# A change to a kernel

A Trainium2 kernel in raw Bass. Each change is traced through the code before it is run; then its result is given, and at the end why.

## The inputs

From the reference program:

~~~python
D_MODEL = 1024
BATCH = 1
SEQ = 256
DEPTH = 2
N_MIXERS = 2
N_CONV_LAYERS = (DEPTH + 1) // 2
N_ATTN_LAYERS = DEPTH // 2
D_FF = 2816
CONV_WIDTH = 31
N_HEADS = 16
HEAD_DIM = D_MODEL // N_HEADS
D_ATTN = N_HEADS * HEAD_DIM
BLOCK_Q = 128
RMS_EPS = 1e-6
LN_EPS = 1e-5
_first_inputs = first_inputs
_narrow_inputs = first_inputs
DEPTH_2 = 1
MLA_HEADS = 8
MLA_NOPE = 128
MLA_ROPE = 64
MLA_V = 128
Q_LORA = 384
KV_LORA = 256
MOBA_HEADS = 8
MOBA_HD = 128
MOBA_BLOCK = 256
MOBA_TOPK = 3
MOBA_QCHUNK = 32
Q_BLOCK = 128
CONV_W = 3
ROPE_THETA = 10000.0
EPS = 1e-6
NEG = -1e30
N_BRANCH = 2
OFF_QLAT = 0
OFF_KVLAT = OFF_QLAT + Q_LORA
OFF_KPE = OFF_KVLAT + KV_LORA
OFF_MOBA = OFF_KPE + MLA_ROPE
OFF_GATE = OFF_MOBA + 3 * MOBA_HEADS * MOBA_HD
IN_COLS = OFF_GATE + N_BRANCH * D_MODEL
F32 = jnp.float32
DEPTH_3 = 1
ATT_HEADS = 8
ATT_HEAD_DIM = 64
ATT_QK_WIDTH = ATT_HEADS * 2 * ATT_HEAD_DIM
ATT_V_WIDTH = ATT_HEADS * 2 * ATT_HEAD_DIM
SSD_EXPAND = 2
SSD_HEAD_DIM = 64
def setup_inputs(seed=0):
    out = dict(first_inputs(seed))
    for name, value in second_inputs(seed + 1).items():
        if name != "x":
            out[name + "_2"] = value
    for name, value in third_inputs(seed + 2).items():
        if name != "x":
            out[name + "_3"] = value
    return out
def setup_inputs(seed=0):
    import zlib
    import numpy as np
    out = dict(_drawn_inputs(seed))
    spreads = {}
    factors = {'attn_norm_2': 8.0,
     'b_gate_2': 8.0,
     'q_norm_2': 8.0,
     'w_uq_2': 8.0,
     'kv_norm_2': 8.0,
     'w_o_mla_2': 2.685,
     'w_o_moba_2': 2.929,
     'ffn_norm_2': 8.0,
     'conv_b_2': 8.0,
     'conv_b_3': 3.359,
     'ssd_norm_w_3': 3.728,
     'lambda_q1_3': 3.079,
     'lambda_k1_3': 3.336,
     'lambda_q2_3': 3.204,
     'lambda_k2_3': 5.418,
     'subln_w_3': 8.0,
     'norm_ffn_w_3': 2.777,
     'b_group_router_3': 5.216,
     'b_expert_router_3': 8.0,
     'final_norm_w_3': 2.75}
    for name, (base, spread) in spreads.items():
        noise = np.random.default_rng([zlib.crc32(name.encode()), seed]).standard_normal(out[name].shape)
        drawn = base * np.exp(spread * noise) if base else spread * noise
        out[name] = jnp.asarray(drawn.astype(out[name].dtype))
    for name, factor in factors.items():
        out[name] = (out[name] * factor).astype(out[name].dtype)
    return out
~~~

## The kernel

This version passes the check below. Parts that the changes do not touch are left out, as marked.

~~~python
from contextlib import ExitStack
import numpy as np
import concourse.bass as bass
from concourse import mybir
P = 128
T = 2
S = T * P
DM = 1024
KC = DM // P
FF = 2816
FC = FF // P
NSLOT = 4
# ... lines 13 to 16 left out
NEXP, HID = 64, 512
SLOTS = 64
# ... lines 19 to 23 left out
ACT, ALU, AX = mybir.ActivationFunctionType, mybir.AluOpType, mybir.AxisListType.X
def constant_columns():
    r = np.arange(P)
    ident = np.eye(P)
    lt = (r[:, None] < r[None, :]).astype(np.float32)
# ... lines 29 to 85 left out
class Chain:
    def __init__(self, eng, sem):
        self.eng, self.sem = eng, sem
        self.count = {}
        self.loop = None
# ... lines 91 to 93 left out
        sem = done if done is not None else self.sem
# ... lines 95 to 102 left out
    def mark(self, ins):
        ins.then_inc(self.sem, 1)
        self.count[self.sem.name] = self.count.get(self.sem.name, 0) + 1
# ... lines 106 to 115 left out
class Core:
    def __init__(self, nc, ctx, arg):
        self.nc, self.ctx, self.arg = nc, ctx, arg
        sb, ps = self.sb, self.ps = self._sbuf, self._psum
        self.xT = sb("xT", [P, KC, S])
        self.hR = sb("hR", [P, KC, S])
        self.hT = sb("hT", [P, KC, S])
        self.rstd = sb("rstd", [P, S])
        self.both = sb("both", [P, 2 * S])
# ... lines 125 to 127 left out
        self.big = sb("big", [P, 24, S])
        self.xn = self.big[:, 0:KC, :].rearrange("p (t c) n -> p t (c n)", t=T)
        self.gains = sb("gains", [P, 2 * KC])
        self.par = sb("par", [P, N_PARAM])
        self.row = sb("row", [P, N_ROW])
        self.con = sb("con", [P, CONST_ARRAY.shape[1]])
        self.wk = sb("wk", [P, 9216])
        self.ss = sb("ss", [P, 16])
        self.bank = ps("bank", [P, 8, 512])
# ... lines 137 to 141 left out
        self.par_loaded = self.sem("par_loaded")
        self.row_loaded = self.sem("row_loaded")
        self.pos_loaded = self.sem("pos_loaded")
        self.x_done = self.sem("x_done")
# ... lines 146 to 153 left out
    def sem(self, name):
        return self.ctx.enter_context(self.nc.semaphore(name))
    def c(self, name):
        a, b = CONST[name]
        return self.con[:, a:b]
# ... lines 159 to 170 left out
def rows_of(w, c0, n, k0=0, k=None):
    rows = w[k0 * P:(k0 + k) * P, c0:c0 + n] if k else w[:, c0:c0 + n]
    return rows.rearrange("(a p) n -> p a n", p=P)
class Stage:
    TOTAL = {}
# ... lines 176 to 181 stand in the diff
        self.base = {}
        self.name_sems(self.shared_sem)
        self.u0 = k.take_units(self.UNITS)
# ... lines 185 to 193 left out
    def at(self, sem, value):
        return value + self.base[sem.name]
# ... lines 196 to 207 left out
    def pe(self, pe):
        pass
# ... lines 210 to 215 left out
class Setup(Stage):
    fence = False
    def name_sems(self, sem):
        self.turned = sem("turned")
    def __init__(self, k, name):
        super().__init__(k, name)
        k.x_turn += 1
        self.x = k.wk[:, 0:T * DM].rearrange("p (t n) -> p t n", t=T)
# ... lines 224 to 227 left out
    def act(self, act, chain):
        k = self.k
        act.dma_start(k.par[:, :], k.arg["params"]).then_inc(k.par_loaded, 16)
        act.dma_start(k.row[:, :], k.arg["rows"].to_broadcast([P, N_ROW])).then_inc(k.row_loaded, 16)
        act.dma_start(k.pos[:, :], k.arg["positions_3"].to_broadcast([P, S])).then_inc(k.pos_loaded, 16)
    def pe(self, pe):
        k, nc = self.k, self.k.nc
        pe.wait_ge(k.x_loaded, 16)
        pe.wait_ge(k.con_loaded, 16)
        for b in range(4):
            for c in (2 * b, 2 * b + 1):
                for t in range(T):
                    last = nc.tensor.transpose(k.bank[:, 4 + b, (c % 2) * S + t * P:(c % 2) * S + (t + 1) * P],
                                               self.x[:, t, c * P:(c + 1) * P], k.c("ident"))
            last.then_inc(self.turned, 1)
    def dve(self, dve, chain):
        k, nc = self.k, self.k.nc
# ... lines 245 to 251 stand in the diff
    return ap.rearrange("p (a n) -> p a n", a=2)
def over(row, n):
    return row.rearrange("p (a n) -> p a n", a=1).to_broadcast([P, n, S])
# ... lines 255 to 261 left out
class Norm(Stage):
    KIND = "Norm"
    TOTAL = {"h_ready": 4, "sq_ready": 4, "acc_ready": 1, "sum_ready": 1, "mean_ready": 1, "root_ready": 1, "rstd_ready": 1}
    def name_sems(self, sem):
        self.h_ready = sem("h_ready")
        self.sq_ready = sem("sq_ready")
        self.acc_ready = sem("acc_ready")
# ... lines 269 to 274 left out
    def __init__(self, k, name, gain, scaled=False, column=False):
        self.TOTAL = {**self.TOTAL, "t_ready": 4 * scaled, "col_ready": int(column)}
        super().__init__(k, name)
        self.gain, self.scaled, self.fence = gain, scaled, False
        self.x0 = 4 * (k.x_turn - 1)
    def sq(self, b):
        return self.k.hT[:, 2 * b:2 * b + 2, :]
    def g(self, c):
        return self.k.p(self.gain[0], self.gain[1] + c)
    def act(self, act, chain):
        k, nc = self.k, self.k.nc
        for b in range(4):
            act.wait_ge(k.x_done, self.x0 + b + 1)
# ... lines 288 to 307 stand in the diff
        chain(nc.vector.reciprocal(k.rstd[:, :], k.rstd[:, :]), self.rstd_ready)
        if self.scaled:
            dve.wait_ge(self.h_ready, self.at(self.h_ready, 4))
# ... lines 311 to 315 left out
    def h_waits(self, pe, c):
        if c % 2 == 0:
            pe.wait_ge(self.h_ready, self.at(self.h_ready, c // 2 + 1))
# ... lines 319 to 322 left out
            last = nc.tensor.matmul(k.bank[:, 7, t:t + 1], self.factor()[0:1, t * P:(t + 1) * P], k.c("ones")[0:1, 0:1],
                                    start=True, stop=True)
# ... lines 325 to 328 left out
    def sum(self, pe):
        k, nc = self.k, self.k.nc
        pe.wait_ge(self.acc_ready, self.at(self.acc_ready, 1))
        for c in range(2):
            last = nc.tensor.matmul(k.bank[:, 4, 0:S], k.c("ones"), self.sq(0)[:, c, :], start=c == 0, stop=c == 1)
        last.then_inc(self.sum_ready, 1)
class FinalThenNorm(Norm):
    TOTAL = {"h_ready": 4, "sq_ready": 8, "acc_ready": 1, "sum_ready": 1, "mean_ready": 1, "root_ready": 1, "rstd_ready": 1}
    def __init__(self, k, name, final, gains, column=False):
        super().__init__(k, name, None, True, column)
        self.final, self.gains = final, gains
    def g(self, c):
        return self.k.gains[:, self.gains + c:self.gains + c + 1]
    def factor(self):
        return self.k.both[:, 0:S]
    def fsq(self, b):
        return self.k.big[:, 2 * b:2 * b + 2, :]
    def act(self, act, chain):
        k, nc = self.k, self.k.nc
        for b in range(4):
            act.wait_ge(k.x_done, self.x0 + b + 1)
            nc.scalar.activation(self.sq(b), k.xT[:, 2 * b:2 * b + 2, :], ACT.Square).then_inc(self.sq_ready, 1)
            for c in range(2):
                last = nc.scalar.activation(self.fsq(b)[:, c, :], k.xT[:, 2 * b + c, :], ACT.Square,
                                            scale=k.p(self.final, 2 * b + c))
# ... lines 354 to 371 stand in the diff
        chain(v.tensor_scalar(second, first, EPS6, None, ALU.mult))
        chain(v.scalar_tensor_tensor(second, k.bank[:, 5, 0:S], 1.0 / DM, second, ALU.mult, ALU.add), self.mean_ready)
        dve.wait_ge(self.root_ready, self.at(self.root_ready, 1))
        chain(v.reciprocal(second, second), self.rstd_ready)
    def finish(self, dve, chain):
        k, v = self.k, self.k.nc.vector
        second, first = k.both[:, 0:S], k.both[:, S:2 * S]
        dve.wait_ge(self.h_ready, self.at(self.h_ready, 4))
# ... lines 380 to 386 left out
    def sum(self, pe):
        k, nc = self.k, self.k.nc
        pe.wait_ge(self.acc_ready, self.at(self.acc_ready, 1))
        for bank, of in ((5, self.fsq(0)), (4, self.sq(0))):
            for c in range(2):
                last = nc.tensor.matmul(k.bank[:, bank, 0:S], k.c("ones"), of[:, c, :], start=c == 0, stop=c == 1)
        last.then_inc(self.sum_ready, 1)
class TokenNorm(Norm):
    TOTAL = {"h_ready": 4, "sq_ready": 4, "acc_ready": 1, "sum_ready": 1, "mean_ready": 1, "root_ready": 1, "rstd_ready": 1}
# ... lines 396 to 404 stand in the diff
    def pe(self, pe):
        k, nc = self.k, self.k.nc
        for b in range(4):
            pe.wait_ge(k.x_done, self.x0 + b + 1)
            for t in range(T):
                for c in (2 * b, 2 * b + 1):
# ... lines 411 to 416 stand in the diff
                last = nc.tensor.matmul(k.bank[:, 4, t:t + 1], self.sq(0)[:, c, t * P:(t + 1) * P], k.c("ones")[:, 0:1],
                                        start=c == 0, stop=c == 1)
        last.then_inc(self.sum_ready, 1)
    def act(self, act, chain):
        k, nc = self.k, self.k.nc
        for b in range(4):
            act.wait_ge(k.x_done, self.x0 + b + 1)
            nc.scalar.activation(self.sq(b), k.xT[:, 2 * b:2 * b + 2, :], ACT.Square).then_inc(self.sq_ready, 1)
# ... lines 425 to 453 stand in the diff
        self.squared = sem("squared")
        self.var_ready = sem("var_ready")
        self.root_ready = sem("root_ready")
    def __init__(self, k, name, row):
        super().__init__(k, name)
        self.row = row
# ... lines 460 to 475 left out
class GatedUp(Stage):
    UNITS = FC // 2
    TOTAL = {"up_ready": FC // 2, "scaled": FC, "gate_ready": FC, "hid_done": FC}
    fence = False
# ... lines 480 to 484 left out
    def __init__(self, k, name, norm, w):
        super().__init__(k, name)
        self.norm, self.w = norm, w
# ... lines 488 to 497 left out
    def pe(self, pe):
        k, nc = self.k, self.k.nc
        norm = self.norm
        for n in range(FC):
            j, m = n // 2, n % 2
            if m == 0:
                pe.wait_ge(self.loaded(j), self.loads(j))
            w = k.slot(self.slot_of(j), 0, KC, 512)
            if self.at(self.scaled, n - 3) > 0:
                pe.wait_ge(self.scaled, self.at(self.scaled, n - 3))
            for c in range(KC):
                if n == 0 and c % 2 == 0:
                    pe.wait_ge(norm.h_ready, norm.at(norm.h_ready, c // 2 + 1))
                for h in range(2):
                    last = nc.tensor.matmul(k.bank[:, n % 4, h * S:(h + 1) * S], w[:, c, h * 256 + m * P:h * 256 + (m + 1) * P],
                                            k.hR[:, c, :], start=c == 0 and h == 0, stop=c == KC - 1, skip_group_check=True)
            last.then_inc(k.w_used if m else self.up_ready, 1)
            if n == 0:
                norm.sum(pe)
# ... lines 517 to 532 left out
        norm = self.norm
# ... lines 534 to 544 left out
class ConvUp(GatedUp):
    PAD = S + 2
# ... lines 547 to 557 left out
    def acc(self, n, h):
# ... lines 559 to 572 left out
    def dve(self, dve, chain):
        k, nc = self.k, self.k.nc
        norm = self.norm
# ... lines 576 to 581 left out
        for n in range(FC):
# ... lines 583 to 585 left out
            for tap in (2, 1, 0):
                for h in range(2):
                    acc, src = self.acc(n, h), self.padded(n)[:, h, tap:tap + S]
# ... lines 589 to 596 left out
class Project(Stage):
    TOTAL = {"out_ready": 3}
    fence = False
    def name_sems(self, sem):
        self.out_ready = sem("out_ready")
    def __init__(self, k, name, src, chunks, w, scale=1.0, bias=None, by=None):
        self.UNITS = -(-chunks // 4)
        super().__init__(k, name)
        self.src, self.chunks, self.w, self.scale, self.bias, self.by = src, chunks, w, scale, bias, by
        self.x0 = 4 * k.x_turn
        k.x_turn += 1
    def sp(self, sp):
        for j in range(self.UNITS):
            n = min(4, self.chunks - 4 * j)
            sp.wait_ge(self.k.w_used, self.freed(j))
            sp.dma_start(self.k.slot(self.slot_of(j), 0, n, DM), rows_of(self.w, 0, DM, 4 * j, n)).then_inc(self.loaded(j), UNIT_INC)
    def pe(self, pe):
        k, nc = self.k, self.k.nc
        def one(j, c, o):
            w = k.slot(self.slot_of(j), 0, min(4, self.chunks - 4 * j), DM)
            n = 4 * j + c
            return nc.tensor.matmul(k.bank[:, 4 + o // 2, (o % 2) * S:(o % 2 + 1) * S], w[:, c, o * P:(o + 1) * P],
                                    self.src[:, n, :], start=n == 0 and o % 2 == 0, stop=n == self.chunks - 1,
                                    skip_group_check=True)
        end = self.UNITS - 1
# ... lines 622 to 629 left out
        pe.wait_ge(self.loaded(end), self.loads(end))
# ... lines 631 to 638 left out
    def dve(self, dve, chain):
        k, nc = self.k, self.k.nc
        if self.bias:
            dve.wait_ge(k.x_done, self.x0)
# ... lines 643 to 645 left out
        for b in range(4):
            if b < 3:
                dve.wait_ge(self.out_ready, self.at(self.out_ready, b + 1))
            else:
# ... lines 650 to 655 stand in the diff
    W = S + 30
# ... lines 657 to 660 left out
    fence = False
    def __init__(self, k, name, norm):
        super().__init__(k, name)
        self.norm = norm
# ... lines 665 to 706 left out
        norm = self.norm
# ... lines 708 to 727 left out
        for c, taps, bank in ((6, range(self.TAPS), 4), (7, range(self.TAPS), 5),
                              (5, range(self.TAPS - self.SHARED, self.TAPS), 6)):
# ... lines 730 to 749 left out
    def act(self, act, chain):
        k, nc = self.k, self.k.nc
        def diags(a, b):
            for n in range(a, b):
# ... lines 754 to 758 left out
                nc.scalar.activation(self.diag(n), k.c("ident"), ACT.Copy,
                                     scale=k.p("conv_w_dw", j * KC + c)).then_inc(self.diag_ready, 1)
# ... lines 761 to 791 left out
    def dve(self, dve, chain):
# ... lines 793 to 803 left out
        def tap(c, j):
# ... lines 805 to 807 left out
            else:
                dve.wait_ge(self.tap_done, tapped[c])
                ins = nc.vector.scalar_tensor_tensor(acc, self.shifted(c, j), w, acc, ALU.mult, ALU.add)
# ... lines 811 to 844 left out
class Heads(Stage):
    G = 8
    UNITS = 8
    QT, KT, V = 0, 512, 1024
    FREE = 1536
    def __init__(self, k, name, norm, h, w, q0, k0, v0):
        super().__init__(k, name)
        self.w, self.cols = w, (q0, k0, v0)
        self.norm, self.h = norm, h
# ... lines 854 to 870 left out
        sem, count = self.qk_free(g)
# ... lines 872 to 890 left out
        norm = self.norm
# ... lines 892 to 947 left out
                nc.tensor.matmul(k.bank[:, 4 + h, P:S], k.c("ones"), l1[:, h, S:TRI], start=False, stop=True,
                                 skip_group_check=True)
# ... lines 950 to 1087 left out
            last = nc.tensor.transpose(k.bank[:, 5, n * P:(n + 1) * P], w[:, n * P:(n + 1) * P], k.c("ident"))
# ... lines 1089 to 1136 left out
        for q, cols in ((0, slice(0, P)), (1, slice(P, TRI))):
# ... lines 1138 to 1146 left out
    fence = False
    def __init__(self, k, name, norm, h, w, q0, k0, v0, comp, scale, half, cos, sin, out):
        super().__init__(k, name, norm, h, w, q0, k0, v0)
        self.COMP, self.SCALE, self.half, self.cos, self.sin, self.OUT = comp, scale, half, cos, sin, out
    def qk_free(self, g):
        return self.rope_done, self.at(self.rope_done, g)
    def project(self, pe, g):
        self.project_qk(pe, g)
        if g == 0 and self.h is self.k.hR:
            self.norm.sum(pe)
        self.project_v(pe, g)
        if g == 0 and self.h is self.k.hR:
            self.norm.column(pe)
# ... lines 1160 to 1182 left out
    fence = False
    def __init__(self, k, name, parts, fill, late, lat=None):
        super().__init__(k, name)
        self.heads = [(part, g) for part in parts for g in range(part.G)]
        self.fill, self.late, self.lat = fill, late, lat
    def pe(self, pe):
        part, g = self.heads[0]
# ... lines 1190 to 1195 left out
        for n, (part, g) in enumerate(self.heads):
# ... lines 1197 to 1207 left out
        part, g = self.heads[0]
# ... lines 1209 to 1211 left out
        for n, (part, g) in enumerate(self.heads):
# ... lines 1213 to 1218 left out
        part, g = self.heads[0]
# ... lines 1220 to 1222 left out
        for n, (part, g) in enumerate(self.heads):
# ... lines 1224 to 1230 left out
class Latent(Stage):
    UNITS = 2
    NQ, NKV = 3, 2
    LAT, SQ, VAR, INV, T1 = 5120, 6656, 7936, 8448, 8960
    fence = False
    KIND, TOTAL = "Rms", {"taken": 4, "squared": 1, "sum_ready": 1, "var_ready": 1, "root_ready": 1}
    def __init__(self, k, name, norm):
        super().__init__(k, name)
        self.norm = norm
# ... lines 1240 to 1251 left out
        for dst, src in parts:
# ... lines 1253 to 1255 left out
        for dst, src in parts:
# ... lines 1257 to 1259 left out
    def sq(self, c, n=1):
        return self.k.wk[:, self.SQ + c * S:self.SQ + (c + n) * S]
    def row(self, base, n=2):
        return self.k.wk[:, base:base + n * S]
    def pe(self, pe):
        k, nc = self.k, self.k.nc
        for c in range(6):
            j, m = c // 4, (64 if c == 5 else P)
            if c % 4 == 0:
                pe.wait_ge(self.loaded(j), self.loads(j))
            w = k.slot(self.slot_of(j), 0, KC, 512 if j == 0 else 192)
            for q in range(KC):
                if c == 0:
                    self.norm.h_waits(pe, q)
                last = nc.tensor.matmul(k.bank[0:m, c // 2, (c % 2) * S:(c % 2 + 1) * S], w[:, q, (c % 4) * P:(c % 4) * P + m],
                                        k.hR[:, q, :], start=q == 0, stop=q == KC - 1)
            if c % 2:
                last.then_inc(self.lat_ready if c == 1 else k.w_used, 1)
            if c == 0:
                self.norm.sum(pe)
# ... lines 1280 to 1284 left out
                last = nc.tensor.matmul(k.bank[:, 7, o:o + S], k.c("ones"), self.sq(a + c), start=c == 0, stop=c == n - 1)
# ... lines 1286 to 1332 left out
class Mla(Softmax):
    UNITS = 4
# ... lines 1335 to 1337 left out
    fence = False
# ... lines 1339 to 1341 left out
    def __init__(self, k, name, lat):
        Stage.__init__(self, k, name)
        self.lat, self.h = lat, None
# ... lines 1345 to 1389 left out
        for cols, qs, n in ((slice(0, P), slice(0, P), P), (slice(P, TRI), slice(P, S), S)):
# ... lines 1391 to 1411 left out
    fence = False
# ... lines 1413 to 1415 left out
    def __init__(self, k, name, ya, wa, yb, wb, w_in, ga, gb, bias, heads=None):
        self.heads = heads
        self.per = 1 if yb.shape[1] == KC else 2
        self.UNITS = KC * self.per
        super().__init__(k, name)
        self.ya, self.wa, self.yb, self.wb, self.w_in, self.ga, self.gb, self.bias = ya, wa, yb, wb, w_in, ga, gb, bias
# ... lines 1422 to 1439 left out
        half, src, w, col = self.parts(c)[u][n]
# ... lines 1441 to 1449 left out
    def pe(self, pe):
        k = self.k
        if self.heads:
            pe.wait_ge(self.heads.o_taken, self.heads.at(self.heads.o_taken, self.heads.G))
        for c in range(KC):
            if c >= 2:
                pe.wait_ge(self.merged, self.at(self.merged, c - 1))
            for u, parts in enumerate(self.parts(c)):
                j = c * self.per + u
                if c or u:
                    pe.wait_ge(self.loaded(j), self.loads(j))
                for n in range(0 if c or u else 2, len(parts)):
                    last = self.part(c, u, n)
                last.then_inc(k.w_used, 1)
# ... lines 1464 to 1482 left out
    fence = False
# ... lines 1484 to 1514 left out
        src = ang
        for part in self.TWO_PI:
# ... lines 1517 to 1525 left out
    fence = False
    def __init__(self, k, name, norm):
        super().__init__(k, name)
        self.norm = norm
# ... lines 1530 to 1536 left out
    fence = False
# ... lines 1538 to 1545 left out
    def __init__(self, k, name, heads):
        super().__init__(k, name)
        self.heads = heads
# ... lines 1549 to 1566 left out
                last = nc.tensor.matmul(k.bank[:, 3, n:n + 1], k.big[:, h, t * P:(t + 1) * P], k.c("ones")[:, 0:1],
                                        start=True, stop=True)
# ... lines 1569 to 1596 left out
class StepSizes(Stage):
    UNITS = 1
    SCRATCH = 8448
    fence = False
# ... lines 1601 to 1606 left out
    def __init__(self, k, name, norm):
        super().__init__(k, name)
        self.norm = norm
# ... lines 1610 to 1614 left out
        for dst, src in parts:
            sp.dma_start(dst, src).then_inc(self.loaded(0), UNIT_INC // len(parts))
    def project(self, pe):
        k, nc = self.k, self.k.nc
        pe.wait_ge(self.loaded(0), self.loads(0))
        pe.wait_ge(self.norm.t_ready, self.norm.at(self.norm.t_ready, 4))
        w = k.slot(self.slot_of(0), 0, KC, 32)
        for t in range(T):
            for c in range(KC):
                last = nc.tensor.matmul(k.bank[:, 7, t * 32:(t + 1) * 32], k.hT[:, c, t * P:(t + 1) * P], w[:, c, :],
                                        start=c == 0, stop=c == KC - 1)
        last.then_inc(k.w_used, 1)
# ... lines 1627 to 1630 left out
        nc.tensor.matmul(k.bank[:, 7, 128:160], k.c("ones"), k.sd[:, 2, :], start=True, stop=True).then_inc(self.cum_ready, 1)
# ... lines 1632 to 1635 left out
        chain(nc.scalar.activation(self.scratch(128, 64), self.scratch(64, 64), ACT.Exp, scale=-1.0))
        chain(nc.scalar.activation(self.scratch(128, 64), self.scratch(128, 64), ACT.Ln, bias=1.0), self.log_ready)
# ... lines 1638 to 1659 left out
class Ssd(Stage):
    G, R, D = 8, 4, 64
    UNITS = 16
    PADW = S + 3
    def __init__(self, k, name, sub, dt):
        super().__init__(k, name)
        self.sub, self.dt, self.fill = sub, dt, None
    PAD, CV, SV, SEG, XT, XDT, XW, CB, ZS, TMP, Y = 0, 1036, 2060, 3084, 4108, 4620, 5132, 5388, 5772, 6284, 7308
# ... lines 1668 to 1675 left out
        self.turned = sem("turned")
# ... lines 1677 to 1783 left out
    def act(self, act, chain):
# ... lines 1785 to 1803 left out
        def take_yt(g):
            act.wait_ge(self.yt_ready, g + 1)
            for ch in range(2):
                last = nc.scalar.activation(k.big[:, 2 * g + ch, :], k.bank[:, 4, ch * S:(ch + 1) * S], ACT.Copy,
                                            scale=k.p("ssd_norm_w_3", 2 * g + ch))
# ... lines 1809 to 1840 left out
    def dve(self, dve, chain):
        k, nc = self.k, self.k.nc
        pad = self.w4(self.PAD, 4 * self.PADW).rearrange("p (a n) -> p a n", a=4)
        def conv(g):
# ... lines 1845 to 1847 left out
            for j in (3, 2, 1, 0):
                for n in range(4):
                    c, acc = self.conv_chunk(g, n), self.w4(self.CV + n * S, S)
# ... lines 1851 to 1859 left out
        def per_head(cols, g, t=T):
# ... lines 1861 to 1868 left out
        for g in range(self.G):
# ... lines 1870 to 1906 left out
            chain(nc.vector.reciprocal(k.ss[:, 6:8], k.ss[:, 4:6]))
            for t in range(T):
                last = nc.vector.tensor_scalar(y[:, t * S:(t + 1) * S], y[:, t * S:(t + 1) * S], k.ss[:, 6 + t:7 + t], None, ALU.mult)
# ... lines 1910 to 1917 stand in the diff
        self.exp_in = sem("exp_in")
        self.exp_out = sem("exp_out")
        self.rows_taken = sem("rows_taken")
        self.eid_ready = sem("eid_ready")
    def sp(self, sp):
        s = self.slot_of(0)
        parts = [(self.k.slot(s, 0, KC, 72)[:, :, 0:8], rows_of(self.k.arg["w_group_router_3"][0], 0, 8)),
                          (self.k.slot(s, 0, KC, 72)[:, :, 8:72], rows_of(self.k.arg["w_expert_router_3"][0], 0, 64))]
# ... lines 1926 to 1960 stand in the diff
        sm, wk = k.small, k.wk
        def tt(out, a, b, op, done=None):
            chain(v.tensor_tensor(out, a, b, op), done)
        def cols(a, n):
            return sm[:, a:a + n]
# ... lines 1966 to 1969 left out
        def first_max(src, n, mx, oh, scr):
# ... lines 1971 to 1973 left out
            chain(v.tensor_reduce(cols(30, 2), scr, AX, ALU.min))
            tt(oh, scr, bc(cols(30, 2), n), ALU.is_equal)
        dve.wait_ge(self.k.w_used, self.used(0))
# ... lines 1977 to 1983 stand in the diff
        tt(gl, gl, bg, ALU.add)
        tt(el, el, be, ALU.add)
# ... lines 1986 to 1994 left out
        scr = wk[:, 400:528].rearrange("p (t n) -> p t n", t=T)
        first_max(el, 64, cols(6, 2), k.oh[:, 0, :, :], scr)
        chain(v.scalar_tensor_tensor(el, k.oh[:, 0, :, :], -3e30, el, ALU.mult, ALU.add))
# ... lines 1998 to 2033 stand in the diff
    PAIRS = 2
    def name_sems(self, sem):
# ... lines 2036 to 2042 left out
        self.y_taken = sem("y_taken")
# ... lines 2044 to 2047 left out
    def rounds(self, eng):
        return eng.value_load(self.k.rounds[0:1, 1:2], min_val=1, max_val=NBLK // 4)
    G, XG, SI, HI, HT, Y, GW, TM = 0, 512, 1536, 2048, 2560, 3072, 4096, 4608
    PUT_BANKS = (0, 1, 4, 7)
    NRING = 6
    def __init__(self, k, name, route):
        super().__init__(k, name)
        self.route = route
        self.e_loaded = [k.sem(f"e_loaded{i}") for i in range(self.NRING)]
# ... lines 2057 to 2069 left out
    def w(self, base, n):
        return self.k.wk[:, base:base + n]
    def sp(self, sp):
        k = self.k
        sp.wait_ge(self.route.eid_ready, 1)
        with sp.Fori(0, self.rounds(sp)) as i:
            for s in range(self.PAIRS):
                experts = [sp.value_load(k.eid[0:1, bass.ds(i * 4 + (2 * s + half), 1)], min_val=0, max_val=NEXP - 1)
# ... lines 2078 to 2089 left out
    def pe(self, pe):
        k, nc = self.k, self.k.nc
        def gather():
            g = self.w(self.G, 256)
            for c in range(KC):
                for t in range(T):
                    last = nc.tensor.matmul(k.bank[:, c // 4, (c % 4) * P:(c % 4 + 1) * P], k.xn[:, t, c * P:(c + 1) * P],
                                            g[:, t * P:(t + 1) * P], start=t == 0, stop=t == 1)
            last.then_inc(self.xg_ready, 1)
# ... lines 2099 to 2103 left out
        def block(b, s, i):
            xg, ht = self.w(self.XG, DM), self.w(self.HT, 512)
            pe.wait_ge(self.xg_taken, b + 1)
            for n in range(2):
# ... lines 2108 to 2117 left out
                if n == 0:
                    pe.wait_ge(self.y_taken, b + 1)
# ... lines 2120 to 2127 left out
                last = nc.tensor.transpose(k.bank[:, 2, c * P:(c + 1) * P], self.w(self.HI + c * P, P), k.c("ident"))
# ... lines 2129 to 2133 left out
            for h in range(2):
                for c in range(4):
                    for half, j in enumerate(halves):
                        a = half * SLOTS
                        last = nc.tensor.matmul(k.bank[a:a + SLOTS, 5 + h, :], ht[:, c * P + a:c * P + a + SLOTS],
                                                self.weights(j, c, 4)[:, h * 512:(h + 1) * 512], start=c == 0, stop=c == 3)
# ... lines 2140 to 2147 stand in the diff
                block(i * self.PAIRS + s, s, i)
        pe.wait_ge(self.y_taken, n * self.PAIRS + 1)
        pe.wait_ge(self.gw_ready, n * self.PAIRS + 1)
        pe.wait_ge(self.put_taken, n * (4 * self.PAIRS) + 4)
        pe.wait_ge(self.xg_taken, n * self.PAIRS + 1)
# ... lines 2153 to 2158 stand in the diff
                act.wait_ge(k.w_used, self.used(b * 6 + 3))
                nc.scalar.activation(self.w(self.SI, 512), k.bank[:, 2, :], ACT.Silu).then_inc(self.silu_ready, 1)
                act.wait_ge(self.ht_ready, b + 1)
                nc.scalar.activation(self.w(self.HT, 512), k.bank[:, 2, :], ACT.Copy).then_inc(self.ht_taken, 1)
# ... lines 2163 to 2168 stand in the diff
        slots, part = k.pslot[:, 0:4], k.pslot[:, 4:5]
        def select():
# ... lines 2171 to 2188 left out
        def take_put():
            for n, bank in enumerate(self.PUT_BANKS):
# ... lines 2191 to 2201 stand in the diff
        m = self.PAIRS
# ... lines 2203 to 2220 left out
        chain.sem = self.tail_chain
# ... lines 2222 to 2229 left out
def first_block(k):
    a, big, plan = k.arg, k.big, []
    def ffn(i, n, g):
        norm = Norm(k, f"n{i}{n}", ("norm_g", g * KC))
# ... lines 2234 to 2238 left out
        norm = Norm(k, f"n{i}b", ("norm_g", (3 * i + 1) * KC), scaled=i == 0, column=i == 1)
# ... lines 2240 to 2249 left out
def second_block(k):
    a, big, mt = k.arg, k.big, merged(k)
    w_in = a["w_in_2"][0]
    norm = FinalThenNorm(k, "n2a", "final_g", 0)
# ... lines 2254 to 2258 left out
    plan = [norm, lat, moba, mla, Attentions(k, "att2", [moba, mla], merge.gates, lat.scale, lat), merge,
            Project(k, "out2", mt, KC, a["w_out_2"][0], by=merge)]
    norm = Norm(k, "n2b", ("ffn_norm_2", 0))
    up = ConvUp(k, "cup", norm, a["w_up_2"][0])
    return plan + [norm, up, Project(k, "dn2", big, FC, a["w_down_2"][0], by=up)]
def third_block(k):
    a, big, mt = k.arg, k.big, merged(k)
    w_in = a["w_in_3"][0]
    cos, sin = k.ang[:, 0:S], k.ang[:, S:2 * S]
    norm = FinalThenNorm(k, "n3a", "final_norm_2", KC, column=True)
# ... lines 2269 to 2272 left out
    ssd.fill = merge.gates
# ... lines 2274 to 2281 stand in the diff
    with ExitStack() as ctx:
# ... lines 2283 to 2286 left out
        k.oh = k.sb("oh", [P, 3, T, NEXP])
        k.dest, k.wgt = k.sb("dest", [P, 4]), k.sb("wgt", [P, 4])
        k.drow, k.wrow = k.sb("drow", [P, 2 * S]), k.sb("wrow", [P, 2 * S])
# ... lines 2290 to 2295 stand in the diff
            for stage in plan:
                f = {"pe": stage.pe, "act": stage.act, "dve": stage.dve, "pool": stage.pool}[kind]
# ... lines 2298 to 2327 left out
def kernel(**inputs):
# ... lines 2329 to 2332 left out
    arg = {n: nc.dram_tensor("in_" + n, a.shape, mybir.dt.from_np(a.dtype), kind="ExternalInput").ap()
           for n, a in arrays.items()}
    arg["out"] = nc.dram_tensor("out", (1, S, DM), F32, kind="ExternalOutput").ap()
# ... lines 2336 to 2338 left out
~~~

## The check

Each version is built for the chip and then run in the instruction-level simulator with its race detector on. The run must end, and the outputs must be finite and agree with the reference within bounds. A version can fail by a data race, a semaphore race, a deadlock, NaN or inf, wrong values, a read of memory that it has not written, or a refusal by the build. The simulator fills memory that was never written with NaN and refuses most reads of bytes that still belong to an earlier tile.

## Change 1, to the kernel above

~~~diff
--- before.py
+++ after.py
@@ -176,6 +176,7 @@
     UNITS = 0
     KIND = None
     fence = True
+    then = None
     def __init__(self, k, name):
         self.k, self.name = k, name
         self.kind = self.KIND or type(self).__name__
@@ -245,7 +246,9 @@
         for b in range(4):
             dve.wait_ge(self.turned, b + 1)
             nc.vector.tensor_copy(k.xT[:, 2 * b:2 * b + 2, :], pair(k.bank[:, 4 + b, :])).then_inc(k.x_done, 1)
-        dve.wait_ge(k.par_loaded, 16)
+            if b == 0:
+                dve.wait_ge(k.par_loaded, 16)
+            self.then.step(dve, chain, b)
         for n, (a, b) in enumerate((("final_g", "attn_norm_2"), ("final_norm_2", "norm_mix_w_3"))):
             chain(nc.vector.tensor_tensor(k.gains[:, n * KC:(n + 1) * KC], k.p(a, 0, KC), k.p(b, 0, KC), ALU.mult))
 def pair(ap):
@@ -288,20 +291,21 @@
             nc.scalar.activation(self.sq(b), k.xT[:, 2 * b:2 * b + 2, :], ACT.Square).then_inc(self.sq_ready, 1)
         act.wait_ge(self.mean_ready, self.at(self.mean_ready, 1))
         nc.scalar.activation(k.rstd[:, :], k.rstd[:, :], ACT.Sqrt).then_inc(self.root_ready, 1)
+    def step(self, dve, chain, b):
+        k, nc = self.k, self.k.nc
+        dve.wait_ge(k.x_done, self.x0 + b + 1)
+        for c in (2 * b, 2 * b + 1):
+            last = nc.vector.tensor_scalar(k.hR[:, c, :], k.xT[:, c, :], self.g(c), None, ALU.mult)
+        last.then_inc(self.h_ready, 1)
+        if b >= 2:
+            self.gather(dve, chain, b - 1)
+    def gather(self, dve, chain, b):
+        acc = self.sq(0)
+        dve.wait_ge(self.sq_ready, self.at(self.sq_ready, b + 1))
+        chain(self.k.nc.vector.tensor_tensor(acc, acc, self.sq(b), ALU.add), self.acc_ready if b == 3 else None)
     def dve(self, dve, chain):
         k, nc = self.k, self.k.nc
-        acc = self.sq(0)
-        def gather(b):
-            dve.wait_ge(self.sq_ready, self.at(self.sq_ready, b + 1))
-            chain(nc.vector.tensor_tensor(acc, acc, self.sq(b), ALU.add), self.acc_ready if b == 3 else None)
-        for b in range(4):
-            dve.wait_ge(k.x_done, self.x0 + b + 1)
-            for c in (2 * b, 2 * b + 1):
-                last = nc.vector.tensor_scalar(k.hR[:, c, :], k.xT[:, c, :], self.g(c), None, ALU.mult)
-            last.then_inc(self.h_ready, 1)
-            if b >= 2:
-                gather(b - 1)
-        gather(3)
+        self.gather(dve, chain, 3)
         dve.wait_ge(self.sum_ready, self.at(self.sum_ready, 1))
         chain(nc.vector.tensor_scalar(k.rstd[:, :], k.bank[:, 4, 0:S], 1.0 / DM, EPS6, ALU.mult, ALU.add), self.mean_ready)
         dve.wait_ge(self.root_ready, self.at(self.root_ready, 1))
@@ -354,18 +358,15 @@
             last.then_inc(self.sq_ready, 1)
         act.wait_ge(self.mean_ready, self.at(self.mean_ready, 1))
         nc.scalar.activation(k.both[:, :], k.both[:, :], ACT.Sqrt).then_inc(self.root_ready, 1)
+    def gather(self, dve, chain, b):
+        v = self.k.nc.vector
+        dve.wait_ge(self.sq_ready, self.at(self.sq_ready, 2 * b + 2))
+        chain(v.tensor_tensor(self.sq(0), self.sq(0), self.sq(b), ALU.add))
+        chain(v.tensor_tensor(self.fsq(0), self.fsq(0), self.fsq(b), ALU.add), self.acc_ready if b == 3 else None)
     def dve(self, dve, chain):
         k, nc = self.k, self.k.nc
         v = nc.vector
-        for b in range(4):
-            dve.wait_ge(k.x_done, self.x0 + b + 1)
-            for c in (2 * b, 2 * b + 1):
-                last = v.tensor_scalar(k.hR[:, c, :], k.xT[:, c, :], self.g(c), None, ALU.mult)
-            last.then_inc(self.h_ready, 1)
-        for b in range(1, 4):
-            dve.wait_ge(self.sq_ready, self.at(self.sq_ready, 2 * b + 2))
-            chain(v.tensor_tensor(self.sq(0), self.sq(0), self.sq(b), ALU.add))
-            chain(v.tensor_tensor(self.fsq(0), self.fsq(0), self.fsq(b), ALU.add), self.acc_ready if b == 3 else None)
+        self.gather(dve, chain, 3)
         second, first = k.both[:, 0:S], k.both[:, S:2 * S]
         dve.wait_ge(self.sum_ready, self.at(self.sum_ready, 1))
         chain(v.tensor_scalar(first, k.bank[:, 4, 0:S], 1.0 / DM, EPS6, ALU.mult, ALU.add))
@@ -396,9 +397,10 @@
     def name_sems(self, sem):
         super().name_sems(sem)
         self.turned = sem("turned")
+        self.xn_ready = sem("xn_ready")
     def __init__(self, k, name, gain):
         super().__init__(k, name, gain)
-        self.fence = True
+        self.route = None
     def sq(self, b):
         a = 4096 + b * 2 * S
         return pair(self.k.wk[:, a:a + 2 * S])
@@ -411,6 +413,7 @@
                     last = nc.tensor.transpose(k.bank[:, 2 * t + b // 2, (c % 4) * P:(c % 4 + 1) * P],
                                                k.xT[:, c, t * P:(t + 1) * P], k.c("ident"))
         last.then_inc(self.turned, 1)
+        self.route.project(pe, self)
         pe.wait_ge(self.acc_ready, self.at(self.acc_ready, 1))
         for t in range(T):
             for c in range(2):
@@ -425,29 +428,27 @@
         act.wait_ge(self.mean_ready, self.at(self.mean_ready, 1))
         nc.scalar.activation(k.ss[:, 4:6], k.ss[:, 2:4], ACT.Sqrt).then_inc(self.root_ready, 1)
         act.wait_ge(self.rstd_ready, self.at(self.rstd_ready, 1))
+        act.wait_ge(self.turned, 1)
         for t in range(T):
             for h in range(2):
-                nc.scalar.activation(k.xn[:, t, :].rearrange("q (a p) -> q p a", a=KC)[:, h * 64:(h + 1) * 64, :],
-                                     k.bank[:, 2 * t + h, :].rearrange("q (p a) -> q p a", a=KC), ACT.Copy,
-                                     scale=k.ss[:, 6 + t:7 + t])
+                last = nc.scalar.activation(k.xn[:, t, :].rearrange("q (a p) -> q p a", a=KC)[:, h * 64:(h + 1) * 64, :],
+                                            k.bank[:, 2 * t + h, :].rearrange("q (p a) -> q p a", a=KC), ACT.Copy,
+                                            scale=k.ss[:, 6 + t:7 + t])
+        last.then_inc(self.xn_ready, 1)
     def dve(self, dve, chain):
         k, nc = self.k, self.k.nc
-        acc = self.sq(0)
-        for b in range(4):
-            dve.wait_ge(k.x_done, self.x0 + b + 1)
-            for c in (2 * b, 2 * b + 1):
-                last = nc.vector.tensor_scalar(k.hR[:, c, :], k.xT[:, c, :], self.g(c), None, ALU.mult)
-            last.then_inc(self.h_ready, 1)
-        for b in range(1, 4):
-            dve.wait_ge(self.sq_ready, self.at(self.sq_ready, b + 1))
-            chain(nc.vector.tensor_tensor(acc, acc, self.sq(b), ALU.add), self.acc_ready if b == 3 else None)
-        dve.wait_ge(self.turned, 1)
-        for t in range(T):
-            nc.vector.tensor_copy(k.x[:, t, :].rearrange("p (a n) -> p a n", a=2), k.bank[:, 2 * t:2 * t + 2, :])
+        self.gather(dve, chain, 3)
+        self.route.experts.first_sum(chain)
         dve.wait_ge(self.sum_ready, self.at(self.sum_ready, 1))
         chain(nc.vector.tensor_scalar(k.ss[:, 2:4], k.bank[:, 4, 0:2], 1.0 / DM, EPS6, ALU.mult, ALU.add), self.mean_ready)
         dve.wait_ge(self.root_ready, self.at(self.root_ready, 1))
         chain(nc.vector.reciprocal(k.ss[:, 6:8], k.ss[:, 4:6]), self.rstd_ready)
+    def rows(self, dve, chain):
+        k, nc = self.k, self.k.nc
+        dve.wait_ge(self.xn_ready, 1)
+        for t in range(T):
+            last = nc.vector.tensor_copy(k.x[:, t, :].rearrange("p (a n) -> p a n", a=2), k.bank[:, 2 * t:2 * t + 2, :])
+        chain(last)
 class FinalNorm(Stage):
     KIND, TOTAL = "Rms", {"squared": 2, "var_ready": 1, "root_ready": 1}
     def name_sems(self, sem):
@@ -650,6 +651,7 @@
                 dve.wait_ge(k.w_used, self.used(self.UNITS - 1))
             x = k.xT[:, 2 * b:2 * b + 2, :]
             nc.vector.scalar_tensor_tensor(x, pair(k.bank[:, 4 + b, :]), self.scale, x, ALU.mult, ALU.add).then_inc(k.x_done, 1)
+            self.then.step(dve, chain, b)
 class ConvModule(Stage):
     UNITS = 4
     TAPS = 31
@@ -1910,8 +1912,13 @@
             chain(last, self.y_scaled)
 class Route(Stage):
     UNITS = 1
+    fence = False
+    def __init__(self, k, name, norm):
+        super().__init__(k, name)
+        self.norm, self.experts = norm, None
     def name_sems(self, sem):
         self.oh_ready = sem("oh_ready")
+        self.list_ready = sem("list_ready")
         self.rank_ready = sem("rank_ready")
         self.dest_ready = sem("dest_ready")
         self.row_ready = sem("row_ready")
@@ -1926,35 +1933,40 @@
         sp.wait_ge(self.k.w_used, self.freed(0))
         for dst, src in parts:
             sp.dma_start(dst, src).then_inc(self.loaded(0), UNIT_INC // len(parts))
-    def pe(self, pe):
+    def project(self, pe, norm):
         k, nc = self.k, self.k.nc
         pe.wait_ge(self.loaded(0), self.loads(0))
+        pe.wait_ge(norm.h_ready, norm.at(norm.h_ready, 4))
         w = k.slot(self.slot_of(0), 0, KC, 72)
         for t in range(T):
             for c in range(KC):
-                last = nc.tensor.matmul(k.bank[:, 0, t * 72:(t + 1) * 72], k.hR[:, c, t * P:(t + 1) * P], w[:, c, :],
+                last = nc.tensor.matmul(k.bank[:, 5, t * 72:(t + 1) * 72], k.hR[:, c, t * P:(t + 1) * P], w[:, c, :],
                                         start=c == 0, stop=c == KC - 1)
         last.then_inc(k.w_used, 1)
+    def pe(self, pe):
+        k, nc = self.k, self.k.nc
         pe.wait_ge(self.oh_ready, 1)
-        nc.tensor.matmul(k.bank[:, 1, 0:128], k.c("lt"), k.oh[:, 2, :, :], start=True, stop=False, skip_group_check=True)
-        nc.tensor.matmul(k.bank[:, 1, 64:128], k.c("ones"), k.oh[:, 2, 0, :], start=False, stop=True, skip_group_check=True)
         for t in range(T):
-            last = nc.tensor.matmul(k.bank[:, 2, 0:64], k.c("ones"), k.oh[:, 2, t, :], start=t == 0, stop=t == 1)
+            last = nc.tensor.matmul(k.bank[:, 7, 0:64], k.c("ones"), k.oh[:, 2, t, :], start=t == 0, stop=t == 1)
+        nc.tensor.matmul(k.bank[:, 6, 0:128], k.c("lt"), k.oh[:, 2, :, :], start=True, stop=False, skip_group_check=True)
+        last = nc.tensor.matmul(k.bank[:, 6, 64:128], k.c("ones"), k.oh[:, 2, 0, :], start=False, stop=True, skip_group_check=True)
         last.then_inc(self.rank_ready, 1)
+        pe.wait_ge(self.list_ready, 1)
+        nc.tensor.transpose(k.bank[0:1, 4, P:2 * P], k.small[:, 0:1], k.c("ident")).then_inc(self.row_ready, 1)
         pe.wait_ge(self.dest_ready, 1)
-        for b, src in ((3, k.dest), (4, k.wgt)):
+        for b, src in ((5, k.dest), (6, k.wgt)):
             for n in range(4):
                 last = nc.tensor.matmul(k.bank[:, b, n * P:(n + 1) * P], src[:, n:n + 1].to_broadcast([P, P]), k.c("ident"),
                                         start=True, stop=True)
-        nc.tensor.transpose(k.bank[0:1, 5, 0:P], k.small[:, 0:1], k.c("ident")).then_inc(self.row_ready, 1)
+        last.then_inc(self.row_ready, 1)
     def act(self, act, chain):
         k, nc = self.k, self.k.nc
         act.wait_ge(self.exp_in, 1)
         chain(nc.scalar.activation(k.wk[:, 300:316], k.wk[:, 300:316], ACT.Exp))
         chain(nc.scalar.activation(k.small[:, 20:22], k.small[:, 20:22], ACT.Exp), self.exp_out)
-        act.wait_ge(self.row_ready, 1)
-        chain(nc.scalar.activation(k.drow[:, :], k.bank[:, 3, :], ACT.Copy), self.rows_taken)
-        chain(nc.scalar.activation(k.wrow[:, :], k.bank[:, 4, :], ACT.Copy), self.rows_taken)
+        act.wait_ge(self.row_ready, 2)
+        chain(nc.scalar.activation(k.drow[:, :], k.bank[:, 5, :], ACT.Copy), self.rows_taken)
+        chain(nc.scalar.activation(k.wrow[:, :], k.bank[:, 6, :], ACT.Copy), self.rows_taken)
     def dve(self, dve, chain):
         k, nc = self.k, self.k.nc
         v = nc.vector
@@ -1977,7 +1989,7 @@
         logits = wk[:, 0:144].rearrange("p (t n) -> p t n", t=T)
         bg = k.r("b_group_router_3").rearrange("p (t n) -> p t n", t=1).to_broadcast([P, T, 8])
         be = k.r("b_expert_router_3").rearrange("p (t n) -> p t n", t=1).to_broadcast([P, T, 64])
-        psum = k.bank[:, 0, 0:144].rearrange("p (t n) -> p t n", t=T)
+        psum = k.bank[:, 5, 0:144].rearrange("p (t n) -> p t n", t=T)
         gl, el = logits[:, :, 0:8], logits[:, :, 8:72]
         for t in range(T):
             chain(v.tensor_scalar(logits[:, t, :], psum[:, t, :], k.ss[:, 6 + t:7 + t], None, ALU.mult))
@@ -1998,36 +2010,36 @@
         first_max(el, 64, cols(8, 2), k.oh[:, 1, :, :], scr)
         tt(k.oh[:, 2, :, :], k.oh[:, 0, :, :], k.oh[:, 1, :, :], ALU.add, self.oh_ready)
         tt(cols(20, 2), cols(8, 2), cols(6, 2), ALU.subtract, self.exp_in)
+        self.norm.rows(dve, chain)
+        dve.wait_ge(self.rank_ready, 1)
+        cnt = k.bank[:, 7, 0:64]
+        nb, end, big = wk[:, 600:664], wk[:, 664:728], wk[:, 728:792]
+        chain.mark(v.memset(big, 0.0))
+        chain(v.tensor_scalar(nb, cnt, 0.5, None, ALU.is_gt))
+        for n in range(1, S // SLOTS):
+            chain(v.scalar_tensor_tensor(nb, cnt, n * SLOTS + 0.5, nb, ALU.is_gt, ALU.add))
+        chain(v.tensor_tensor_scan(end, nb, big, 0.0, ALU.add, ALU.add))
+        chain(v.tensor_scalar(big, end, k.c("row"), None, ALU.is_le))
+        chain(v.tensor_reduce(cols(1, 1), big, AX, ALU.add))
+        chain(v.tensor_scalar(cols(0, 1), cols(1, 1), float(NEXP - 1), None, ALU.min), self.list_ready)
+        chain(v.tensor_scalar(cols(2, 1), end[:, NEXP - 1:NEXP], 3.0, None, ALU.add))
+        chain(v.tensor_copy(k.rounds[0:1, 0:1], cols(2, 1)[0:1, :]))
+        chain(v.tensor_single_scalar(k.rounds[0:1, 1:2], k.rounds[0:1, 0:1], 2, ALU.logical_shift_right))
+        tt(nb, end, nb, ALU.subtract)
+        dve.wait_ge(self.row_ready, 1)
+        chain(v.tensor_copy(k.eid[0:1, :], k.bank[0:1, 4, P:2 * P]), self.eid_ready)
+        slots = wk[:, 800:928].rearrange("p (t n) -> p t n", t=T)
+        chain(v.scalar_tensor_tensor(slots, nb.rearrange("p (t n) -> p t n", t=1).to_broadcast([P, T, 64]), float(SLOTS),
+                                     k.bank[:, 6, 0:128].rearrange("p (t n) -> p t n", t=T), ALU.mult, ALU.add))
+        for c in range(2):
+            tt(scr, slots, k.oh[:, c, :, :], ALU.mult)
+            chain(v.tensor_reduce(k.dest[:, 2 * c:2 * c + 2], scr, AX, ALU.add))
         dve.wait_ge(self.exp_out, 1)
         chain(v.tensor_reduce(cols(10, 2), ge, AX, ALU.add))
         chain(v.tensor_scalar(cols(12, 2), cols(20, 2), 1.0, None, ALU.add))
         tt(cols(12, 2), cols(12, 2), cols(10, 2), ALU.mult)
         chain(v.reciprocal(k.wgt[:, 0:2], cols(12, 2)))
-        tt(k.wgt[:, 2:4], k.wgt[:, 0:2], cols(20, 2), ALU.mult)
-        dve.wait_ge(self.rank_ready, 1)
-        cnt = k.bank[:, 2, 0:64]
-        nb, end, big = wk[:, 600:664], wk[:, 664:728], wk[:, 728:792]
-        chain(v.tensor_scalar(nb, cnt, 0.5, None, ALU.is_gt))
-        for n in range(1, S // SLOTS):
-            chain(v.scalar_tensor_tensor(nb, cnt, n * SLOTS + 0.5, nb, ALU.is_gt, ALU.add))
-        chain(v.memset(big, 0.0))
-        chain(v.tensor_tensor_scan(end, nb, big, 0.0, ALU.add, ALU.add))
-        tt(nb, end, nb, ALU.subtract)
-        slots = wk[:, 800:928].rearrange("p (t n) -> p t n", t=T)
-        chain(v.scalar_tensor_tensor(slots, nb.rearrange("p (t n) -> p t n", t=1).to_broadcast([P, T, 64]), float(SLOTS),
-                                     k.bank[:, 1, 0:128].rearrange("p (t n) -> p t n", t=T), ALU.mult, ALU.add))
-        for c in range(2):
-            tt(scr, slots, k.oh[:, c, :, :], ALU.mult)
-            chain(v.tensor_reduce(k.dest[:, 2 * c:2 * c + 2], scr, AX, ALU.add))
-        chain(v.tensor_scalar(wk[:, 728:792], end, k.c("row"), None, ALU.is_le))
-        chain(v.tensor_reduce(cols(1, 1), wk[:, 728:792], AX, ALU.add))
-        chain(v.tensor_scalar(cols(0, 1), cols(1, 1), float(NEXP - 1), None, ALU.min), self.dest_ready)
-        dve.wait_ge(self.row_ready, 1)
-        chain(v.tensor_scalar(cols(2, 1), end[:, NEXP - 1:NEXP], 3.0, None, ALU.add))
-        chain(v.tensor_copy(k.rounds[0:1, 0:1], cols(2, 1)[0:1, :]))
-        chain(v.tensor_single_scalar(k.rounds[0:1, 1:2], k.rounds[0:1, 0:1], 2, ALU.logical_shift_right))
-        chain(v.tensor_copy(k.eid[0:1, :], k.bank[0:1, 5, 0:P]), self.eid_ready)
-        chain(v.tensor_copy(k.pslot[:, 0:1], k.c("row")))
+        tt(k.wgt[:, 2:4], k.wgt[:, 0:2], cols(20, 2), ALU.mult, self.dest_ready)
 class Experts(Stage):
     UNITS = NBLK * 3
     ROUND = 12
@@ -2140,8 +2152,11 @@
                         if h and c == 3:
                             last.then_inc(k.w_used, 1)
         pe.sem_inc(self.put_taken, 4)
+        pe.wait_ge(self.route.norm.xn_ready, 1)
         pe.wait_ge(self.sel_ready, 1)
         gather()
+        pe.wait_ge(self.route.rows_taken, 2)
+        pe.wait_ge(self.route.eid_ready, 1)
         n = self.rounds(pe)
         with pe.Fori(0, n) as i:
             for s in range(self.PAIRS):
@@ -2153,6 +2168,7 @@
         put(1)
     def act(self, act, chain):
         k, nc = self.k, self.k.nc
+        act.wait_ge(self.route.eid_ready, 1)
         with act.Fori(0, self.rounds(act)) as i:
             for s in range(self.PAIRS):
                 b = i * self.PAIRS + s
@@ -2163,6 +2179,8 @@
                 act.wait_ge(k.w_used, self.used(b * 6 + 5))
                 nc.scalar.activation(self.w(self.Y, DM).rearrange("p (a n) -> p a n", a=2), k.bank[:, 5:7, :],
                                      ACT.Copy).then_inc(self.y_taken, 1)
+    def first_sum(self, chain):
+        chain(self.k.nc.vector.memset(self.w(self.Y, DM), 0.0), self.y_taken)
     def dve(self, dve, chain):
         k, nc = self.k, self.k.nc
         v = nc.vector
@@ -2191,11 +2209,11 @@
                 x = k.x[:, n // 2, (n % 2) * 512:(n % 2 + 1) * 512]
                 chain(v.tensor_tensor(x, k.bank[:, bank, :], x, ALU.add), self.put_taken)
         chain.credit(self.put_taken, 4)
-        chain(v.memset(self.w(self.Y, DM), 0.0), self.y_taken)
         chain(v.memset(self.w(self.GW + S, S), 0.0), self.gw_ready)
+        chain.mark(v.tensor_copy(part, k.c("row")))
         chain(v.tensor_copy(slots, k.dest[:, :]))
-        chain(v.tensor_copy(part, k.c("row")))
         select()
+        dve.wait_ge(self.route.rows_taken, 2)
         dve.wait_ge(self.xg_ready, 1)
         take_tokens()
         n = self.rounds(dve)
@@ -2274,8 +2292,9 @@
     plan = [norm, ScaledAngles(k, "ang", norm), diff, dt, Attentions(k, "att3", [diff], dt.project, norm.finish), sub, ssd, merge,
             Project(k, "out3", mt, KC, a["w_out_3"][0], by=merge),
             TokenNorm(k, "n3b", ("norm_ffn_w_3", 0))]
-    route = Route(k, "route")
-    return plan + [route, Experts(k, "moe", route), FinalNorm(k, "f3", "final_norm_w_3")]
+    route = plan[-1].route = Route(k, "route", plan[-1])
+    experts = route.experts = Experts(k, "moe", route)
+    return plan + [route, experts, FinalNorm(k, "f3", "final_norm_w_3")]
 def stages(k):
     return [Setup(k, "setup")] + first_block(k) + second_block(k) + third_block(k) + [Store(k, "store")]
 def build(nc, arg, only=None):
@@ -2290,6 +2309,9 @@
         k.eid, k.rounds = k.sb("eid", [P, P], I32), k.sb("rounds", [P, 2], I32)
         k.small, k.pslot = k.sb("small", [P, 40]), k.sb("pslot", [P, 8])
         plan = (only or stages)(k)
+        for stage, norm in zip(plan, plan[1:]):
+            if isinstance(norm, Norm):
+                stage.then = norm
         block = ctx.enter_context(nc.Block())
         def run(eng, kind, chain=None):
             fences = 0
~~~

### Trace

1. Hunks in order.
 - Stage: `then = None`.
 - Setup.dve: `par_loaded` is waited at b == 0, then `self.then.step(dve, chain, b)`.
 - Norm: `step` and `gather` are split out; hR, hT, `h_ready`, `sq_ready`, `acc_ready`.
 - FinalThenNorm: its own `gather` over hT and big.
 - TokenNorm: `fence = True` goes, `xn_ready` arrives, `route.project` is called on PE, `rows` is split off; banks 0-3, 4, 5, k.x, xn.
 - Project.dve: calls `then.step` after each x_done.
 - Route: unfenced; `list_ready`; logits in bank 5, ranks in 6, counts in 7, expert row in bank 4 columns 128:256, then 5 and 6 for dest and wgt; reordered DVE.
 - Experts: waits on `xn_ready`, `rows_taken`, `eid_ready`; `first_sum`; `chain.mark`.
 - third_block and build: wiring of route, experts and `then`.

2. Is `then` ever None where it is used? Callers are Setup and Project. out2 is followed by `norm` n2b, dn2 by n3a, out3 by TokenNorm; the last stage of the first block is followed by n2a. Each is a Norm subclass, so `isinstance(norm, Norm)` holds. The order inside the first block is partly left out, but every Project there must feed a norm. `plan[-1].route = Route(k, "route", plan[-1])` evaluates the right side first, while plan[-1] is still TokenNorm. Closed on the printed lines.

3. Norm.step counts. Setup: x_turn becomes 1, so the first norm has `self.x0` = 0. b=0: copy gives x_done 1, step waits 1, writes hR chunks 0,1, h_ready 1. b=2: h_ready 3, then `gather(1)` waits sq_ready base+2. b=3: `gather(2)`, base+3. Norm.dve then runs `gather(3)`, base+4, with acc_ready once. This matches TOTAL 4 and 1.
 Could DVE now block inside Project on an ACT that waits for DVE? ACT's square b=1 needs only x_done x0+2, already given by b=1. No cycle. In FinalThenNorm, `2 * b + 2` is 4, 6, 8 for b = 1, 2, 3, equal to two increments per block. Closed.

4. Gains and parameters. `g(c)` in the first step reads k.par on DVE; the wait on `par_loaded` precedes step(0). k.gains is written at the end of Setup.dve through chain and first read in a later Project's step on the same engine. Closed.

5. hR is now written while Project's PE is still busy. b=0 writes chunks 0,1 after x_done+1, when PE may be computing later banks. The readers of hR in the preceding GatedUp are earlier PE matmuls, and the Trainium skill's TensorE page states that MATMULs start and complete in program order, so out_ready covers them. Project reads `self.src`, printed as big or mt. hT was already overwritten chunk by chunk in the same window by ACT. Where merged(k) puts mt, and what the first block's Projects read, is left out.

6. Earlier h_ready. It used to imply that DVE had read all of banks 4-7; now h_ready 1 implies bank 4 only. Does a consumer write banks 5-7 on a partial h_ready? GatedUp uses `k.bank[:, n % 4` and for n=0 waits through all chunks. Latent c=0 writes bank 0 and waits all eight chunks. `sum` writes 4, 5 after acc_ready, which follows all x_done. TokenNorm's transposes go to `2 * t + b // 2`, banks 0-3. Heads' and ConvModule's first projections are left out. The printed ones close.

7. fsq into big. ACT writes big[0:2] after x_done+1 as before; DVE now adds into fsq(0) at b=2, after ACT's own write of those bytes. Only the adder's timing changes, ordered by sq_ready. Closed.

8. TokenNorm without its fence. sq(b) occupies wk 4096:6144, written by ACT from x_done+1 on. PE may still be reading mt for later banks. If mt lay in those columns this would be a race; mt's place is left out, so it stays open as a residual risk. xn is big[0:8], written after `rstd_ready`, hence after all Project matmuls. Closed for big.

9. TokenNorm on PE and banks. `route.project` waits loaded and h_ready 4, so DVE has read bank 5 (x_done 4). Its `w_used` falls after Project's and before Experts', in unit order. Then acc_ready and the sum into bank 4 columns 0:2, whose Project data DVE read at b=0. Banks 0-3: ACT waits `turned`; DVE `rows` waits `xn_ready`, so ACT and DVE never read the same bank together. That matters, as the skill's PSUM page says even read against read collides. Closed.

10. Route's banks. Counts go to 7 and ranks to 6, long after x_done 4. In bank 6 `start=True` covers 0:128 and the second matmul adds on 64:128. rank_ready sits on the last matmul; bank 7's came earlier in order. The transpose to bank 4 waits list_ready; DVE's bank 4 read for the mean finished before. Bank 5 for dest: DVE's logits read precedes dest_ready by chain. Bank 6 for wgt: DVE's `slots` read of bank 6 also precedes dest_ready, now on the last wgt op. row_ready is 1 by the transpose, 2 by the last matmul, in PE order; DVE waits 1, ACT waits 2. Closed.

11. Route's data. `big` is memset through `chain.mark`, which increments with no printed wait. wk 728:792 has no earlier Route reader. The next chain call counts the same sem, and the scan follows it. The scan reads big before `tensor_scalar(big, ...)` overwrites it. `nb` is still the count when `end` is built, and `end - nb` comes afterwards. cols 0 holds the list before list_ready; rounds are written before eid_ready. `ge` at 300:316 and cols 20 are not touched by the moved ops. wgt and dest are both written before dest_ready. Values are the same.

12. Does anything read rounds, eid, drow or wrow early? PE waits eid_ready before `self.rounds(pe)`; ACT has the new wait; SP already had one; DVE writes rounds itself. DVE waits rows_taken 2 after `select()`; select's body is left out, but the operands set up just before it are slots and part. PE's gather writes banks 0, 1 after sel_ready, which follows rows on DVE, and reads xn after xn_ready. Blocks write 5, 6 after rows_taken 2, when ACT has read them; PUT bank 4 comes after eid_ready. Closed.

13. `first_sum`: memset of wk 3072:4096 on DVE after gather(3), so after w_used of the last Project unit; any mt there is already consumed. sq starts at 4096, disjoint. y_taken gets its 1 from DVE exactly once, and the old memset is gone. GW+S = 4352:4608 overlaps sq(0), but PE's sum over it ended before sum_ready, which DVE waited. Closed.

14. Removed lines. The copy of row into `pslot[:, 0:1]` is dropped, but Experts writes slots 0:4 from dest before select. `part` is marked, then the slots copy is chained on the same sem, so both land before select.

15. Deadlock over the tail. ACT order: squares, sqrt, xn, exp_in, row_ready 2. DVE raises exp_in before waiting xn_ready, and dest_ready needs exp_out, which ACT gives before it waits row_ready. PE's order (oh, list, dest) follows DVE's. No cycle.

16. Weighing. No printed line shows a fault. The riskiest access is ACT's square into wk 4096:6144, dependent on where mt lies; next is the early PE start under partial h_ready, closed for printed consumers. Forecast: the version passes, with a data race as the main alternative.

Verdict before the run: it passes the check (chance of passing: 69 in 100).

### Result

The version passed the check. It also gave the right result on a Trainium2 chip.

## Why change 1 passed

A near version failed with a data race:

~~~text
PsumBankConflict: PSUM bank conflict (core 0): DVE READ(bank) and the earlier Activation READ(bank) both use PSUM bank 0, partitions 0-31, and nothing orders them: the earlier instruction is Activation instruction #611 and engine DVE is only synchronized with Activation instructions through #610.
Prior Instruction I-8844 : ACT Activation wait:S[Norm_turned]>=1 out=[dt.float32@big_set:[[6144, 128], [1, 64], [128, 8]]] in=[dt.float32@bank_set:[[4096, 128], [1, 512]], 0, dt.float32@ss_set+6:[[16, 128], [1, 1]], 0] func=ActivationFunctionType.Copy 
[cut]
~~~

From that version to this one:

~~~diff
--- before.py
+++ after.py
@@ -446,5 +446,5 @@
     def rows(self, dve, chain):
         k, nc = self.k, self.k.nc
-        dve.wait_ge(self.turned, 1)
+        dve.wait_ge(self.xn_ready, 1)
         for t in range(T):
             last = nc.vector.tensor_copy(k.x[:, t, :].rearrange("p (a n) -> p a n", a=2), k.bank[:, 2 * t:2 * t + 2, :])
~~~

The accesses in question are those to PSUM banks 0-3. After `turned`, ACT reads them into `k.xn`, and DVE reads the same banks into `k.x` in `rows`. `turned` orders both after PE's transposes, but not against each other. In this version `rows` starts with `dve.wait_ge(self.xn_ready, 1)`. ACT raises `xn_ready` on the last of its four activations, and the Trainium skill's PSUM page states that the ScalarE queue is strict FIFO, so all four reads are covered.

The near version differs only in that line: it waited for `turned`. Its message names the pair, a DVE read of bank 0, partitions 0-31, and Activation #611, which reads bank 0 from column 0 and writes `big_set`: the first `k.xn` activation. DVE was synchronized only through #610.

The kernel before the change also waited for `turned`, but there the copies stood before the reciprocal that raises `rstd_ready`, and ACT waited for `rstd_ready` before reading. Moving the copies into `rows`, after that increment, removed this order; `xn_ready` restores one in the other direction.

The deciding rule is in the message and in the PSUM page, which measured ScalarE-read against VectorE-read on one bank and quadrant as a `PSUM_COLLISION` on trn2. The near version on a chip: not run.

The trace in hindsight. Step 9 decided it: "ACT waits `turned`; DVE `rows` waits `xn_ready`", with the read-against-read rule. Step 16 ranked `wk 4096:6144` as the riskiest access; the near version broke on the pair that step 9 closed. Steps 5, 6, 8 and 12 rested partly on left-out lines: the place of `mt`, the first block's Projects, the first projections of Heads and ConvModule, and the body of `select`. The pass with the race detector on reports no race at any of them in the simulator; the correct chip result shows one good run, not the order of those accesses.

To carry over. When a PSUM read is moved past the increment that ordered another engine's read of the same bank, check for a new wait between the two readers: a shared wait on the producer does not order them, and ScalarE and VectorE reads of one bank and quadrant collide.
